# A change to a kernel

A Trainium2 kernel in raw Bass. Each change is traced through the code before it is run; then its result is given, and at the end why.

## The inputs

From the reference program:

~~~python
D_MODEL = 2048
BATCH = 1
SEQ = 256
DEPTH = 1
HEAD_DIM = 128
N_HEADS_SB = (D_MODEL // HEAD_DIM) // 2
N_HEADS_DSA = (D_MODEL // HEAD_DIM) - N_HEADS_SB
SB_WIDTH = N_HEADS_SB * HEAD_DIM
DSA_WIDTH = N_HEADS_DSA * HEAD_DIM
IDX_HEADS = 16
IDX_DIM = 64
TOPK_MAX = 256
ROPE_THETA = 500000.0
ROPE_FRACTION = 4
D_FF = 5504
CONV_WIDTH = 3
Q_BLOCK = 128
EPS = 1e-6
NEG_BIG = -1e30
COL_SIZES = (
    SB_WIDTH, SB_WIDTH, SB_WIDTH,
    DSA_WIDTH, HEAD_DIM, HEAD_DIM,
    IDX_HEADS * IDX_DIM, IDX_DIM,
    IDX_HEADS,
)
IN_COLS = sum(COL_SIZES)
SPLIT_POINTS = tuple(int(v) for v in np.cumsum(COL_SIZES)[:-1])
_first_inputs = first_inputs
_narrow_inputs = first_inputs
DEPTH_2 = 2
CHUNK = 64
A_HEADS = 6
A_DIM = A_HEADS * HEAD_DIM
B_HEADS = 6
B_Q_LORA = 512
B_KV_LORA = 256
B_NOPE = 128
B_ROPE = 64
B_V = 128
B_DIM = B_HEADS * B_V
ROPE_THETA_2 = 10000.0
C_HEADS = 4
C_QK = 64
C_V = 2 * C_QK
C_DIM = C_HEADS * C_V
REL_BUCKETS = 32
REL_MAX_DIST = 128
def setup_inputs(seed=0):
    out = dict(first_inputs(seed))
    for name, value in second_inputs(seed + 1).items():
        if name != "x":
            out[name + "_2"] = value
    return out
def setup_inputs(seed=0):
    import zlib
    import numpy as np
    out = dict(_drawn_inputs(seed))
    spreads = {}
    factors = {'norm_g_2': 8.0,
     'b_forget_2': 4.833,
     'mla_q_norm_g_2': 8.0,
     'w_uq_2': 4.701,
     'mla_kv_norm_g_2': 8.0,
     'w_ukv_2': 3.452,
     'lambda_q1_2': 8.0,
     'lambda_k1_2': 8.0,
     'lambda_q2_2': 64.0,
     'lambda_k2_2': 64.0,
     'diff_subln_g_2': 8.0,
     'rel_bias_2': 2.907,
     'final_norm_g_2': 8.795}
    for name, (base, spread) in spreads.items():
        noise = np.random.default_rng([zlib.crc32(name.encode()), seed]).standard_normal(out[name].shape)
        drawn = base * np.exp(spread * noise) if base else spread * noise
        out[name] = __import__('jax').numpy.asarray(drawn.astype(out[name].dtype))
    for name, factor in factors.items():
        out[name] = (out[name] * factor).astype(out[name].dtype)
    return out
~~~

## The kernel

This version passes the check below. Parts that the changes do not touch are left out, as marked.

~~~python
from contextlib import ExitStack
import numpy as np
import concourse.bass as bass
from concourse import mybir
F32 = mybir.dt.float32
F32R = mybir.dt.float32r
I32 = mybir.dt.int32
ALU = mybir.AluOpType
ACT = mybir.ActivationFunctionType
AX = mybir.AxisListType
P = 128
T = 256
# ... lines 13 to 68 left out
def build_program(nc, x, c, positions, w_ada, b_ada, norm1_g, w_in, sb_norm_g, dsa_norm_g, w_out, norm2_g,
# ... lines 70 to 76 left out
    with ctx:
# ... lines 78 to 98 left out
        PS = ctx.enter_context(nc.psum_tensor("PS", [P, 8, 512], F32))
        sems = {}
        def S(name):
            if name not in sems:
                sems[name] = ctx.enter_context(nc.semaphore(name))
            return sems[name]
# ... lines 105 to 250 left out
        def three_terms(pe, parts, hi_at, lo_at, first, last):
            def term(part, k, start=False, stop=False):
                bank, o, lh, ll, wh, wl, *stationary = part
# ... lines 254 to 258 left out
            for part in parts:
                term(part, 0, start=first and part[0] not in seen)
                seen.add(part[0])
                term(part, 1)
            pe.wait_ge(S("lo_done"), lo_at)
            left = [part[0] for part in parts]
            for part in parts:
                left.remove(part[0])
                mm = term(part, 2, stop=last and part[0] not in left)
# ... lines 268 to 316 left out
        def ada_reduce(pe, u, bank=7):
# ... lines 318 to 346 left out
        def ada_out(dve, u, bank=7):
# ... lines 348 to 357 left out
        def ada_kts(part, s8):
            if part == 3:
                return range(12 + s8, 13 + s8) if s8 < 4 else range(0)
            return range(4 * part + s8 // 2, 4 * part + s8 // 2 + s8 % 2)
# ... lines 362 to 364 left out
        def chunk_sp(sp, ph, it, par, n=None, ada=None):
# ... lines 366 to 407 left out
        def first_hooks(who, prep, lead=3):
# ... lines 409 to 419 left out
        def head_sp(sp, i):
            c, s = HEAD[i]
            slot_sp(sp, first_pieces[c], prod["w_in"].g0 + i, s)
        def head_hi(act, q):
            hi(act, prod["w_in"].g0 + q // 2, 0, 4, q % 2, 2 * 496)
        def head_lo(dve, q):
            lo(dve, prod["w_in"].g0 + q // 2, 0, q % 2, 2 * 496)
# ... lines 427 to 503 left out
        def piece_pe(pe, pc, after, stat=None):
# ... lines 505 to 939 left out
        def prep_w_in(who, tally):
            def go(eng, kp):
                if who == "pe":
                    if kp < 7:
                        ge(eng, S("h_dve"), kp)
# ... lines 945 to 954 left out
        def prep_x(who, l, scale, tally):
            x0 = 8 + 8 * l
            def go(eng, kp):
                if who == "pe":
                    eng.wait_ge(S("x_add"), x0 + 2 * (kp // 2 + 1))
                    if kp in (2, 3):
                        eng.wait_ge(S("h_dve"), tally.at("ts") - 1)
# ... lines 962 to 975 left out
        def late_x(who, prep, add=None):
# ... lines 977 to 982 left out
        def turn_split(eng, who, kp, tally, src, scale, bias, bank=None, ft=None, dst=None):
# ... lines 984 to 986 left out
            if who == "pe":
                if bank is None:
                    ge(eng, S("h_dve"), t0 - 3)
# ... lines 990 to 996 left out
            if who == "dve":
# ... lines 998 to 1004 left out
                op.then_inc(S("h_dve"), 1)
            elif who == "act":
                eng.wait_ge(S("h_dve"), t0 + 1)
# ... lines 1008 to 1011 left out
        def input_norm(who, l, tally, chain=None):
# ... lines 1013 to 1037 left out
            def bias_pe(eng):
                eng.wait_ge(S("rel_in"), 32)
                eng.wait_ge(S("h_dve"), tally.at("ts"))
# ... lines 1041 to 1059 left out
        def turn(eng, who, jobs, tally, bank=None):
# ... lines 1061 to 1222 left out
        def rope(eng, chain, view, start, heads, pitch, off, half, cos, sin, tmp):
            def part(o):
# ... lines 1225 to 1228 left out
            x1, x2 = part(0), part(half)
# ... lines 1230 to 1342 left out
        def run_up(eng, who, prep, stat=None, tally=None):
# ... lines 1344 to 1397 left out
            for i in range(2):
                for part in range(4):
                    pair(i * 4 + (part + 1), (0, 1), ada=(i + 10, part))
# ... lines 1401 to 1560 left out
        def ix_dve(dve, gi, part, chain):
# ... lines 1562 to 1566 left out
            for i in heads[part * half:(part + 1) * half]:
# ... lines 1568 to 1576 left out
            if part:
# ... lines 1578 to 1648 left out
        def block1_beside(eng, who, tally, chain=None):
# ... lines 1650 to 1662 left out
            for gi in range(len(IXG)):
# ... lines 1664 to 1668 left out
                else:
                    for part in range(2):
                        at(t + 4 + part, lambda e, gi=gi, part=part: ix_dve(e, gi, part, chain))
# ... lines 1672 to 1805 left out
        def part(col, per, t, hf, r=slice(0, P)):
# ... lines 1807 to 1811 left out
        def fox_jobs(l):
# ... lines 1813 to 1823 left out
            return [dict(qk=lambda hf, i=i: [(part(AQ, 6, i, hf), upto(AQ, 6, 6 + i, hf))],
# ... lines 1825 to 1837 left out
        def diff_jobs(l):
            jobs = []
            for i in range(4):
                for s in range(2):
                    r = slice(64 * s, 64 * s + 64)
                    job = dict(qk=lambda hf, i=i, r=r: [(part(CQ, 4, i, hf, r), upto(CQ, 4, 4 + i, hf, r))],
# ... lines 1844 to 1893 left out
        def block2_beside(eng, who, l, tally, chain=None):
# ... lines 1895 to 1905 left out
            for part, t in (("act", 21), ("dve", 22), ("act_scale", 23), ("pe", 24)):
                if part.startswith(who):
                    at(t, lambda part=part: latent_norm(eng, part, l, tally, chain))
# ... lines 1909 to 1946 left out
        def scale_row(eng, who, l, tally):
            if who == "pe":
                eng.wait_ge(S("osc_diag"), l + 1)
                eng.wait_ge(S("h_dve"), tally.at("ts"))
# ... lines 1951 to 1954 left out
                eng.wait_ge(S("osc_row"), l + 1)
        def rope_q(dve, l, chain):
            evicted(dve, pieces[l][6])
            rp = CST[:, C_ROPE:C_ROPE + P].rearrange("p (h i) -> p h i", h=2)
            rope(dve, chain, QR, 0, 6, 64, 0, 32, rp[:, :, 0:32], rp[:, :, 32:64], WK[:, 0:1536])\
                .then_inc(S("rope_q"), 1)
        def block2_tail(eng, who, l, tally, chain=None):
            def go(e, kt):
                if who == "dve" and kt == 2:
                    diff_scale(e, l, chain)
                for k in range(2):
                    if kt == (4 if who == "pe" else 7) + k:
                        if who == "pe" and k == 0:
                            e.wait_ge(S("dn_out"), l + 1)
                        turn(e, who, [merged2_turns(l)[k]], tally, 7)
            return go
        def att2_turns_b():
            return [(lambda j, h: QR[:, h, j * P:(j + 1) * P], tiles(QR, 0, P, 2), 2, None),
                    (lambda j, h: QR[:, h, T:T + P], tiles(QR, T, P, 1), 1, None),
                    (lambda j, h: KXv[:, h, :], tiles(KXv, 0, P, 1), 1, None)]
        def merged2_turns(l):
            return [(lambda j, h, k=k: b2(h, CQ + (2 * k + j) * P),
                     MT[:, 12 + 2 * k:14 + 2 * k, :].rearrange("p j (h x) -> p j h x", h=2), 2,
                     [SUBC[:, l:l + 1]] * 2) for k in range(2)]
        def merged2(kt):
            return AD[:, 1024 + kt * T:1024 + (kt + 1) * T] if isinstance(kt, int) else \
                AD[:, bass.ds(kt * T + 1024, T)]
        def ffn_src(kt):
            return BIG[:, kt * T:(kt + 1) * T] if isinstance(kt, int) else BIG[:, bass.ds(kt * T, T)]
        def merged1_src(kt):
            return merged1(kt)
        def latent_split(eng, who, l, kp, tally):
            col = lambda kt: BCQ + kt * P
            sc = lambda kt: (PV[:, V_MQ + 4 * l + kt:V_MQ + 4 * l + kt + 1] if kt < 4 else
                             PV[:, V_MK + 2 * l + kt - 4:V_MK + 2 * l + kt - 3])
            turn_split(eng, who, kp, tally, lambda j, h: b2(h, col(2 * kp + j)), sc, None,
                       dst=tuple(t[:, kp * 512:(kp + 1) * 512] for t in (LATHI, LATLO)))
        def latent_norm(eng, part, l, tally, chain=None):
            at = [0, 512, 1024, 1280]
            parts = [(b2(h, c, n), WK[:, at[i]:at[i] + n])
                     for i, (c, n, h) in enumerate(((BCQ, 512, 0), (BCQ, 512, 1), (BCKV, 256, 0), (BCKV, 256, 1)))]
            if part == "act":
                evicted(eng, pieces[l][1])
            if part in ("act", "dve", "pe"):
                k = rms(eng, part, parts, [512, 512, 256, 256], tally, chain)
            if part == "act_scale":
                eng.wait_ge(S("rm_r"), tally.at("rm"))
                for h in range(2):
                    op = eng.activation(b2(h, BCQ, 512), b2(h, BCQ, 512), ACT.Copy, scale=ST[:, 24 + h:25 + h])
                op.then_inc(S("ln_act"), 1)
            elif part == "dve":
                for h in range(2):
                    op = eng.tensor_scalar(b2(h, BCKV, 256), b2(h, BCKV, 256), ST[:, 26 + h:27 + h], None, ALU.mult)
                op.then_inc(S("ln_dve"), 1)
            elif part == "pe":
                eng.wait_ge(S("ln_act"), l + 1)
                eng.wait_ge(S("ln_dve"), l + 1)
        def diff_stats(eng, who, l, tally, chain=None):
            parts = [(b2(h, CQ + i * P), WK[:, (4 * h + i) * P:(4 * h + i + 1) * P]) for h in range(2) for i in range(4)]
            rms(eng, who, parts, [P] * 8, tally, chain)
        def diff_scale(dve, l, chain):
            for h in range(2):
                v = b2(h, CQ, 512).rearrange("p (a x) -> p a x", a=4)
                op = dve.tensor_tensor(v, v, ST[:, 24 + 4 * h:28 + 4 * h].unsqueeze(2).broadcast_to((P, 4, P)),
                                       ALU.mult)
            chain(op)
            evicted(dve, pieces[l][-1])
            for h in range(2):
                op = dve.tensor_tensor(b2(h, CQ, 512), b2(h, CQ, 512), b2(h, CG, 512), ALU.mult)
            op.then_inc(S("dn_out"), 1)
        WEV1 = prod["w_in"].c0 + 11
        NSET, NLATE = 11, 12
        block = ctx.enter_context(nc.Block())
        @block.sync
        def _(sp):
            ty = Tally()
            sp.dma_start(TR0[:, 0:16], c.rearrange("a (p k) -> p (a k)", p=P)).then_inc(S("c_in"), 16)
            for u in range(4):
                for kt in range(KT):
                    ada_load(sp, u, kt)
# ... lines 2035 to 2042 stand in the diff
            head_sp(sp, 10)
            head_sp(sp, 11)
            for m in range(4):
                ada_load(sp, *mac_of(m))
            block1_input(sp, "sp", None)
            gate_row_out(sp, "sp", 0)
            def gate1_in(sp, i):
                if i == 7:
                    sp.wait_ge(S("ds_full"), 4)
                    for half in range(2):
                        gate_row_in(sp, 0, half, GROW1[half])
            kout(sp, "sp", "w_out", w_out[0], 16, None, ty, macs=MAC_OUT, order=W_OUT_ORDER, early=gate1_in)
            run_up(sp, "sp", None)
            for i in range(4):
                down_load(sp, i)
            sp.wait_ge(S("ada_red"), 12)
            gate_row_out(sp, "sp", 1)
            for half in range(2):
                gate_row_in(sp, 1, half, GROW2[half])
            sp.wait_ge(S("rel_w"), 16)
            sp.dma_start(AD[:, 1024:1024 + D], final_norm_g.rearrange("(a n) -> a n", a=1).broadcast_to((P, D)))\
              .then_inc(S("fin_in"), 16)
            ra = rel_dram.ap()
            toeplitz = bass.AP(tensor=ra.tensor, offset=0, ap=[[1, P], [REL, 4], [1, T]])
            sp.dma_start(AD[:, 3072:4096].rearrange("p (a k) -> p a k", a=4), toeplitz).then_inc(S("rel_in"), 16)
            sp.dma_start(AD[:, 4096:4096 + P], table[:, C_FLIP:C_FLIP + P]).then_inc(S("rel_in"), 16)
            kout(sp, "sp", "w_down", w_down[0], FT, None, ty, ahead=range(4))
            for l in range(2):
                block2_input(sp, "sp", l)
                kout(sp, "sp", f"w_out_2{l}", w_out_2[l], 16, None, ty)
            sp.wait_ge(S("st_hi"), 16 + 2 * FT + 32 + 17)
            sp.dma_start(WK[:, 0:D], final_norm_g_2.rearrange("(a n) -> a n", a=1).broadcast_to((P, D)))\
              .then_inc(S("fin_in"), 16)
            for h, o, by_act, by_dve in ((0, 0, 1, 0), (0, 1024, 2, 1), (1, 1024, 2, 3), (1, 0, 3, 3)):
                sp.wait_ge(S("y_act"), by_act)
                ge(sp, S("y_dve"), by_dve)
                sp.dma_start(out[0, h * P:(h + 1) * P, o:o + 1024], Xv[:, h, o:o + 1024]).then_inc(S("y_out"), 16)
            sp.wait_ge(S("y_out"), 64)
        @block.scalar
        def _(act):
            ty = Tally()
            chain = Chain(act, S("act_chain"))
            act.wait_ge(S("c_in"), 16)
            act.activation(TR0[:, 32:48], TR0[:, 0:16], ACT.Exp, scale=-1.0).then_inc(S("c_exp"), 1)
            rows = BIG[:, 2 * D:2 * D + 6 * P].rearrange("p (t x) -> p t x", t=6)
            act.dma_start(CST[:, :], table[:, 0:C_W]).then_inc(S("set_in"), 16)
            o = 0
            for vec, n in ((norm1_g[0], 16), (sb_norm_g[0], 8), (dsa_norm_g[0], 8), (norm2_g[0], 16),
                           (norm_g_2.rearrange("l n -> (l n)"), 32), (mla_q_norm_g_2.rearrange("l n -> (l n)"), 8),
                           (mla_kv_norm_g_2.rearrange("l n -> (l n)"), 4),
                           (diff_subln_g_2.rearrange("l n -> (l n)"), 2), (final_norm_g, 16)):
                act.dma_start(rows[o:o + n, 0, :], vec.rearrange("(r x) -> r x", x=P)).then_inc(S("set_in"), 16)
                o += n
            act.dma_start(rows[0:96, 5, :], b_ada[0].rearrange("(r x) -> r x", x=P)).then_inc(S("set_in"), 16)
            act.wait_ge(S("x_in"), 32)
            prep_norm(act, "act", ty, chain)
            with nc.allow_non_contiguous_dma(reason="256 positions"):
                act.dma_start(TR0[:, 16:18].bitcast(I32), positions.rearrange("a (h p) -> p (a h)", p=P))\
                  .then_inc(S("set_late"), 16)
            act.dma_start(rows[0:2 * FT, 1, :], conv_b[0].rearrange("(r x) -> r x", x=P)).then_inc(S("set_late"), 16)
            for i in range(3):
                act.dma_start(rows[0:2 * FT, 2 + i, :], conv_w[0, i].rearrange("(r x) -> r x", x=P))\
                  .then_inc(S("set_late"), 16)
            for i, v in enumerate((lambda_q1_2, lambda_k1_2, lambda_q2_2, lambda_k2_2)):
                act.dma_start(WK[0:1, 1536 + i * P:1536 + (i + 1) * P], v.rearrange("l n -> (l n)").rearrange("(a n) -> a n", a=1))\
                  .then_inc(S("set_late"), 16)
            act.dma_start(TR0[0:32, 20:24], rel_bias_2).then_inc(S("set_late"), 16)
            act.dma_start(WK[0:32, 2304:2304 + REL], onehot).then_inc(S("set_late"), 16)
            act.dma_start(BFG, b_forget_2.rearrange("l n -> (l n)").rearrange("(a n) -> a n", a=1)
# ... lines 2112 to 2118 stand in the diff
                        act.activation(TRIG[:, 1], TR0[:, 48:96].rearrange("p (h i) -> p h i", h=2), ACT.Sin)
                        act.activation(TRIG[:, 0], TR0[:, 96:144].rearrange("p (h i) -> p h i", h=2), ACT.Sin)\
# ... lines 2121 to 2129 stand in the diff
            block1_input(act, "act", block1_beside(act, "act", ty))
            stick_breaking_start(act, "act", ty)
            kout(act, "act", "w_out", w_out[0], 16, merged1_src, ty, order=W_OUT_ORDER, ahead=(0, 1, 8, 9),
                 early=stick_breaking_rest(act, "act", ty), wait=stick_breaking_rows("act"),
                 beside=lambda e, kt: rms_x_squares(e, 0, 0, b1_junk) if kt == 8 else None)
            up_hi(act, 0)
            up_hi(act, 1)
            prep_norm(act, "act", ty, chain, x0=0, before_scale=lambda e: (up_hi(e, 2), up_hi(e, 3)))
            act.wait_ge(S("scol"), 5)
            run_up(act, "act", prep_turn("act", None, None, ty))
            prep = prep_x("act", 0, None, ty)
            kout(act, "act", "w_down", w_down[0], FT, ffn_src, ty, ahead=(0, 1),
                 wait=lambda e, kt: e.wait_ge(S("ff_out"), kt // 2 + 1), beside=early_x("act", 0, prep, None))
            for l in range(2):
                block2_input(act, "act", l, first=late_x("act", prep), second=input_norm("act", l, ty, chain),
                             beside=block2_beside(act, "act", l, ty))
                turned(act, ty)
                out2_start(act, "act", l, ty)
                prep = prep_x("act", 1, None, ty)
                kout(act, "act", f"w_out_2{l}", w_out_2[l], 16, merged2, ty, beside=early_x("act", 1, prep, None) if l == 0
                     else lambda e, kt: (rms_x_squares(e, 24, 0, xn_junk), ty.add("rm_sq", 4)) if kt == 8 else None,
                     early=block2_tail(act, "act", l, ty), ahead=(0, 1, 2), split_ahead=(0, 1),
                     wait=lambda e, kt, l=l: turned(e, ty) if kt == 12 else
                     e.wait_ge(S("gated2"), 2 * l + 1 + kt // 6) if kt in (0, 6) else None)
            final_tail(act, "act", ty)
        @block.vector
        def _(dve):
            ty = Tally()
            chain = Chain(dve, S("dve_chain"))
            dve.wait_ge(S("c_exp"), 1)
            e = TR0[:, 32:48]
            chain(dve.tensor_scalar(e, e, 1.0, None, ALU.add))
            chain(dve.reciprocal(e, e))
            dve.tensor_tensor(CS, TR0[:, 0:16], e, ALU.mult).then_inc(S("c_silu"), 1)
            dve.wait_ge(S("c_silu"), 1)
            dve.wait_ge(S("x_in"), 32)
            prep_norm(dve, "dve", ty, chain)
            dve.wait_ge(S("set_in"), 16 * NSET)
            dve.wait_ge(S("par_mm"), 1)
            dve.tensor_copy(PV[:, 0:V_CB], PS[:, 6, 0:V_CB])
            dve.tensor_copy(BADA[:, :], PS[:, 4, 384:480]).then_inc(S("par_out"), 1)
            dve.wait_ge(S("par_out"), 1)
            def later_parameters():
                dve.wait_ge(S("set_late"), 16 * NLATE)
                dve.wait_ge(S("par_mm"), 2)
                dve.tensor_copy(PV[:, V_CB:V_W], PS[:, 5, 0:V_W - V_CB])
                dve.tensor_scalar(WK[0:4, 1024:1024 + REL], PS[0:4, 4, 0:REL], 8.0, None, ALU.mult)\
                   .then_inc(S("rel_t"), 1)
                dve.tensor_tensor(PV[:, V_NG:V_NG + 16], PV[:, V_NG:V_NG + 16], PV[:, V_FN:V_FN + 16], ALU.mult)
                for l in range(2):
                    op = dve.tensor_scalar(SUBC[:, l:l + 1], PV[:, V_SL + l:V_SL + l + 1], 1.0 - LAM0[l], None, ALU.mult)
                chain(op)
            def angles():
                ang = TR0[:, 48:96].rearrange("p (h i) -> p h i", h=2)
                rnd = TR0[:, 96:144].rearrange("p (h i) -> p h i", h=2)
                pos = TR0[:, 18:20]
                chain(dve.tensor_copy(pos, TR0[:, 16:18].bitcast(I32)))
                for h in range(2):
                    op = dve.tensor_scalar(ang[:, h], CST[:, C_INV:C_INV + 24], pos[:, h:h + 1], None, ALU.mult)
                chain(op)
                chain(dve.tensor_scalar(rnd, ang, float(1 / (2 * np.pi)), 12582912.0, ALU.mult, ALU.add))
                chain(dve.tensor_scalar(rnd, rnd, 12582912.0, None, ALU.subtract))
                two_pi, parts = 2 * np.pi, []
                for bits in (5, 16, 40):
                    part = float(np.float32(np.floor(two_pi * 2.0 ** bits) / 2.0 ** bits)) if bits < 40 else float(two_pi)
                    parts.append(part)
                    two_pi -= part
                for part in parts:
                    chain(dve.scalar_tensor_tensor(ang, rnd, -part, ang, ALU.mult, ALU.add))
                chain(dve.tensor_scalar(ang, ang, 3.1415925, -3.1415925, ALU.min, ALU.max))
                chain(dve.scalar_tensor_tensor(rnd, ang, -1.0, ang, ALU.mult, ALU.max))
                dve.tensor_scalar(rnd, rnd, -1.0, float(np.pi / 2), ALU.mult, ALU.add).then_inc(S("ang"), 1)
                for l in range(2):
                    for z in range(2):
                        q, k = (WK[0:1, 1536 + (2 * z + s) * P + 64 * l:1600 + (2 * z + s) * P + 64 * l] for s in range(2))
                        o = q
                        op = dve.tensor_tensor_reduce(o, q, k, 1.0, 0.0, ALU.mult, ALU.add,
                                                      TR0[0:1, 144 + 2 * z + l:145 + 2 * z + l])
                op.then_inc(S("lam_dot"), 1)
            def lambdas():
                dve.wait_ge(S("lam_exp"), 1)
                chain(dve.tensor_tensor(TR0[0:1, 28:30], TR0[0:1, 26:28], TR0[0:1, 24:26], ALU.subtract))
                for l in range(2):
                    op = dve.tensor_scalar(TR0[0:1, 28 + l:29 + l], TR0[0:1, 28 + l:29 + l], LAM0[l], None, ALU.subtract)
                op.then_inc(S("lam_row"), 1)
            prep = prep_w_in("dve", ty)
            for s in range(4):
                for q in range(max(6 * s - 2, 0), 6 * s):
                    head_lo(dve, q)
# ... lines 2219 to 2227 stand in the diff
                ada_out(dve, s)
                dve.wait_ge(S("ada_out"), s + 1)
                dve.scalar_tensor_tensor(SCOL[:, 4 * s:4 * s + 4], MODC[:, 16 + 4 * s:20 + 4 * s], 1.0,
                                         PV[:, V_N1 + 4 * s:V_N1 + 4 * s + 4], ALU.add, ALU.mult).then_inc(S("scol"), 1)
# ... lines 2232 to 2238 stand in the diff
            for q in (22, 23):
                head_lo(dve, q)
                head_mac(dve, q)
            dve.wait_ge(S("rel_w"), 16)
            block1_input(dve, "dve", block1_beside(dve, "dve", ty, chain))
            stick_breaking_start(dve, "dve", ty)
            def add_out(e, kt):
                if kt == 1:
                    kout_add(e, "dve", "w_out", 16, 0, ty, True, GROW1, 32)
                if kt == 6:
                    ada_out(e, 8, 1)
            kout(dve, "dve", "w_out", w_out[0], 16, merged1_src, ty, macs=MAC_OUT, beside=add_out, order=W_OUT_ORDER,
                 ahead=(0, 8, 9), early=stick_breaking_rest(dve, "dve", ty, chain), wait=stick_breaking_rows("dve"))
            kout_add(dve, "dve", "w_out", 16, 1, ty, True, GROW1, 32, own_last=True, between=lambda e: up_lo(e, 0))
            ada_out(dve, 9, 2)
            dve.wait_ge(S("ada_out"), 10)
            dve.scalar_tensor_tensor(SCOL, MODC[:, 64:80], 1.0, PV[:, V_N2:V_N2 + 16], ALU.add, ALU.mult)\
               .then_inc(S("scol"), 1)
            dve.wait_ge(S("scol"), 5)
            dve.wait_ge(S("x_add"), 8)
            prep_norm(dve, "dve", ty, chain, x0=0)
            run_up(dve, "dve", prep_turn("dve", lambda kt: SCOL[:, kt:kt + 1], lambda kt: MODC[:, 48 + kt:49 + kt], ty),
                   stat=ty.at("ts"))
            ffn_dve_gate(dve, 21, 1)
            prep = prep_x("dve", 0, lambda kt: PV[:, V_NG + kt:V_NG + kt + 1], ty)
            kout(dve, "dve", "w_down", w_down[0], FT, ffn_src, ty, ahead=(0,),
                 beside=early_x("dve", 0, prep, lambda e: kout_add(e, "dve", "w_down", FT, 0, ty, True, GROW2)))
            add = lambda e: kout_add(e, "dve", "w_down", FT, 1, ty, True, GROW2)
            def gains(i):
                if i == 0:
                    dve.wait_ge(S("fin_in"), 32)
                final_gain(dve, i % 2, i // 2, ty.add("rm_sq"), ty)
            for l in range(2):
                block2_input(dve, "dve", l, first=late_x("dve", prep, add), second=input_norm("dve", l, ty, chain),
                             beside=block2_beside(dve, "dve", l, ty, chain))
                out2_start(dve, "dve", l, ty, chain)
                prep = prep_x("dve", 1, lambda kt: PV[:, V_NG + 16 + kt:V_NG + 17 + kt], ty)
                first = lambda e, l=l: kout_add(e, "dve", f"w_out_2{l}", 16, 0, ty, False)
                add = lambda e, l=l: kout_add(e, "dve", f"w_out_2{l}", 16, 1, ty, False)
                kout(dve, "dve", f"w_out_2{l}", w_out_2[l], 16, merged2, ty, beside=early_x("dve", 1, prep, first) if l == 0
                     else lambda e, kt, first=first: first(e) if kt == 1 else gains(kt - 10) if 10 <= kt < 14 else None,
                     early=block2_tail(dve, "dve", l, ty, chain), ahead=(0, 1), split_ahead=(0, 1))
            final_tail(dve, "dve", ty, chain)
        @block.gpsimd
        def _(pool):
            ty = Tally()
            chain = Chain(pool, S("pool_chain"))
            pool.memset(KX[:, :], 0.0).then_inc(S("kx_zero"), 1)
            prep = prep_turn("pool", None, None, ty)
            for kp in range(8):
                prep(pool, kp)
            for z in range(2):
                kout_add(pool, "pool", "w_out", 16, z, ty, True, own_last=z == 1)
            run_up(pool, "pool", prep, stat=ty.at("ts"), tally=ty)
            kout_add(pool, "pool", "w_down", FT, 0, ty, True)
            for l in range(2):
                prep = prep_x("pool", l, None, ty)
                for kp in range(8):
                    if kp == 4 and l == 0:
                        kout_add(pool, "pool", "w_down", FT, 1, ty, True)
                    prep(pool, kp)
                for kp in range(3):
                    latent_split(pool, "pool", l, kp, ty)
                rp = CST[:, C_ROPE:C_ROPE + P].rearrange("p (h i) -> p h i", h=2)
                evicted(pool, pieces[l][1])
                chain(rope(pool, chain, B2, BKR, 1, 64, 0, 32, rp[:, :, 0:32], rp[:, :, 32:64], WK[:, 1536:1792]))
                for z in range(2):
                    op = pool.tensor_copy(KXv[:, :, 64 * z:64 * z + 64], B2[:, :, BKR:BKR + 64])
                op.then_inc(S("rope_k"), 1)
                pool.wait_ge(S("sm_o_out"), outputs(8 + 20 * l + 12))
                pool.wait_ge(S("silu"), 6 * l + 3)
                pool.tensor_tensor(AD[:, 1024:2560], tiles2(AQ, 6, 0, 6), tiles2(AG, 6, 0, 6), ALU.mult).then_inc(S("gated2"), 1)
                pool.wait_ge(S("silu"), 6 * l + 6)
                pool.tensor_tensor(AD[:, 2560:4096].rearrange("p (z n) -> p z n", z=2), B2[:, :, BCQ:BCQ + 768],
                                   tiles2(AG, 6, 6, 6).rearrange("p (z n) -> p z n", z=2), ALU.mult).then_inc(S("gated2"), 1)
        @block.tensor
        def _(pe):
            ty = Tally()
            for kt in range(8):
                ada_matvec(pe, 0, kt)
            pe.wait_ge(S("set_in"), 16 * NSET)
            rows = BIG[:, 2 * D:2 * D + 6 * P].rearrange("p (t x) -> p t x", t=6)
            pe.transpose(PS[:, 6, 0:V_CB], rows[0:V_CB, 0, :], CST[0:V_CB, C_ID:C_ID + V_CB])
            pe.transpose(PS[:, 4, 384:480], rows[0:96, 5, :], CST[0:96, C_ID:C_ID + 96]).then_inc(S("par_mm"), 1)
            for kt in range(8, 13):
                ada_matvec(pe, 0, kt)
            prep_norm(pe, "pe", ty)
            normed(pe, 2)
            pe.wait_ge(S("par_out"), 1)
            prep = prep_w_in("pe", ty)
            def later_parameters():
                pe.wait_ge(S("set_late"), 16 * NLATE)
                for i in range(4):
                    pe.transpose(PS[:, 5, 86 * i:86 * i + 86], rows[0:86, i + 1, :], CST[0:86, C_ID:C_ID + 86])
                pe.matmul(PS[0:4, 4, 0:REL], TR0[0:32, 20:24], WK[0:32, 2304:2304 + REL], start=True, stop=True)\
                  .then_inc(S("par_mm"), 1)
            prep(pe, 0)
            for kt in range(13, KT):
                ada_matvec(pe, 0, kt)
            ada_columns(pe, 0)
            for s in range(4):
                prep(pe, 2 * s + 1)
                for i in range(6):
                    head_pe(pe, 6 * s + i)
                    if s == 0 and i == 1:
# ... lines 2344 to 2358 stand in the diff
            block1_input(pe, "pe", block1_beside(pe, "pe", ty))
            stick_breaking_start(pe, "pe", ty)
            def reduce_8(e, kt):
                if kt == 4:
                    e.wait_ge(S("x_gated"), 4)
                    ada_reduce(e, 8, 1)
            kout(pe, "pe", "w_out", w_out[0], 16, None, ty, beside=reduce_8, order=W_OUT_ORDER,
                 early=stick_breaking_rest(pe, "pe", ty))
            ada_reduce(pe, 9, 2)
            keep_busy(pe, 3, 9)
            pe.wait_ge(S("ada_out"), 10)
            prep_norm(pe, "pe", ty)
            normed(pe, 3)
            run_up(pe, "pe", prep_turn("pe", None, None, ty), stat=ty.at("ts"))
            keep_busy(pe, 7, 5)
            pe.wait_ge(S("ff_conv"), UPN)
            stat = ty.at("ts")
            prep = prep_x("pe", 0, None, ty)
            kout(pe, "pe", "w_down", w_down[0], FT, None, ty, beside=early_x("pe", 0, prep, None))
            for l in range(2):
                base = ty.at("ts") + 4
                block2_input(pe, "pe", l, first=late_x("pe", prep), second=input_norm("pe", l, ty),
                             beside=block2_beside(pe, "pe", l, ty), stat=stat, lat_stat=lambda base=base: base)
                stat = ty.at("ts")
                prep = prep_x("pe", 1, None, ty)
                kout(pe, "pe", f"w_out_2{l}", w_out_2[l], 16, None, ty, second=lambda e: turned(e, ty),
                     beside=early_x("pe", 1, prep, None) if l == 0 else None, early=block2_tail(pe, "pe", l, ty),
                     first_banks=(lambda e, l=l: evicted(e, pieces[l][-1]), lambda e, l=l: evicted(e, pieces[l][-2])),
                     final=l == 1)
_NAMES = ["x", "c", "positions", "w_ada", "b_ada", "norm1_g", "w_in", "sb_norm_g", "dsa_norm_g", "w_out", "norm2_g",
          "w_up", "conv_w", "conv_b", "w_down", "final_norm_g", "norm_g_2", "w_in_2", "b_forget_2", "mla_q_norm_g_2",
          "w_uq_2", "mla_kv_norm_g_2", "w_ukv_2", "lambda_q1_2", "lambda_k1_2", "lambda_q2_2", "lambda_k2_2",
          "diff_subln_g_2", "rel_bias_2", "w_out_2", "final_norm_g_2"]
def kernel(**inputs):
    import concourse.bacc as bacc
    from concourse.bass_utils import run_bass_kernel_spmd
    nc = bacc.Bacc("TRN2", target_bir_lowering=False, num_devices=1)
    table, onehot = constants()
    arrays = {name: np.ascontiguousarray(inputs[name]) for name in _NAMES}
    arrays["table"], arrays["onehot"] = table, onehot
    args = {name: nc.dram_tensor(name, a.shape, mybir.dt.from_np(a.dtype), kind="ExternalInput").ap()
            for name, a in arrays.items()}
    args["out"] = nc.dram_tensor("out", (1, T, D), F32, kind="ExternalOutput").ap()
    build_program(nc, **args)
    result = run_bass_kernel_spmd(nc, [arrays], core_ids=[0])
    return result.results[0]["out"]
~~~

## The check

Each version is built for the chip and then run in the instruction-level simulator with its race detector on. The run must end, and the outputs must be finite and agree with the reference within bounds. A version can fail by a data race, a semaphore race, a deadlock, NaN or inf, wrong values, a read of memory that it has not written, or a refusal by the build. The simulator fills memory that was never written with NaN and refuses most reads of bytes that still belong to an earlier tile.

## Change 1, to the kernel above

~~~diff
--- before.py
+++ after.py
@@ -2035,8 +2035,10 @@
                     if u == 0 and kt in (1, 4):
                         h = kt // 4
                         sp.dma_start(Xv[:, h, :], x[0, h * P:(h + 1) * P, :]).then_inc(S("x_in"), 16)
-                    if kt == 9 or kt in (12, 15) and u < 3:
-                        head_sp(sp, 3 * u + kt // 3 - 3)
+                    if u and kt in (2, 7):
+                        head_sp(sp, 3 * u - (2 if kt == 2 else 1))
+                    if kt == 15:
+                        head_sp(sp, 3 * u)
                     if u == 2 and kt == 8:
                         sp.wait_ge(S("rel_t"), 1)
                         sp.dma_start(rel_dram.ap(), WK[0:4, 1024:1024 + REL]).then_inc(S("rel_w"), 16)
@@ -2112,7 +2114,7 @@
                          .broadcast_to((P, 12))).then_inc(S("set_late"), 16)
             prep = prep_w_in("act", ty)
             for s in range(4):
-                for q in range(max(6 * s - 2, 0), 6 * s + 2):
+                for q in range(max(6 * s - 2, 0), 6 * s + 1):
                     head_hi(act, q)
                     if q == 5:
                         act.wait_ge(S("ang"), 1)
@@ -2121,9 +2123,11 @@
                            .then_inc(S("trig"), 1)
                         act.wait_ge(S("lam_dot"), 1)
                         act.activation(TR0[0:1, 24:28], TR0[0:1, 144:148], ACT.Exp).then_inc(S("lam_exp"), 1)
-                for z in range(2):
-                    prep(act, 2 * s + z)
-                    head_hi(act, 6 * s + 2 + z)
+                prep(act, 2 * s)
+                head_hi(act, 6 * s + 1)
+                prep(act, 2 * s + 1)
+                for q in (6 * s + 2, 6 * s + 3):
+                    head_hi(act, q)
             for q in (22, 23):
                 head_hi(act, q)
             head_out(act, 0)
@@ -2219,9 +2223,7 @@
                 if s == 1:
                     angles()
                     lambdas()
-                for q in range(6 * s, 6 * s + 2):
-                    head_lo(dve, q)
-                if s == 1:
+                if s == 2:
                     dve.wait_ge(S("lam_mm"), 1)
                     dve.tensor_copy(NLAM, PS[:, 6, 480:482]).then_inc(S("lam_out"), 1)
                 ada_rows(dve, s)
@@ -2232,7 +2234,9 @@
                 dve.wait_ge(S("scol"), s + 1)
                 for z in range(2):
                     prep(dve, 2 * s + z)
-                    head_lo(dve, 6 * s + 2 + z)
+                    head_lo(dve, 6 * s + z)
+                for q in (6 * s + 2, 6 * s + 3):
+                    head_lo(dve, q)
                 if s == 0:
                     later_parameters()
             head_mac(dve, 21)
@@ -2344,15 +2348,17 @@
                         later_parameters()
                     if s == 0 and i == 3:
                         pe.wait_ge(S("rel_t"), 1)
+                    if s == 1 and i == 3:
                         pe.wait_ge(S("lam_row"), 1)
-                        pe.wait_ge(S("h_dve"), 2)
+                        pe.wait_ge(S("h_dve"), 4)
                         pe.matmul(PS[:, 6, 480:482], ones[0:1, :], TR0[0:1, 28:30], start=True, stop=True)\
                           .then_inc(S("lam_mm"), 1)
                         pe.wait_ge(S("lam_out"), 1)
-                    if s < 3 and i < 4:
-                        if i == 3:
-                            prep(pe, 2 * s + 2)
-                        for kt in range(4 * i, 4 * i + 4):
+                    if s < 3 and i == 3:
+                        prep(pe, 2 * s + 2)
+                    if s < 3 and i in (0, 2, 3, 4):
+                        part = max(i - 1, 0)
+                        for kt in range(4 * part, 4 * part + 4):
                             ada_matvec(pe, s + 1, kt)
                     if s < 3 and i == 4:
                         ada_columns(pe, s + 1)
~~~

### Trace

1. Hunks, in order.
   - SP: moves the `head_sp` calls for pieces 0..9 among the `ada_load(sp, u, kt)` calls. It touches the w_in slots and the SP issue order.
   - ACT, first part: the leading `head_hi` range ends at `6*s+1` instead of `6*s+2`.
   - ACT, second part: the order becomes prep(2s), hi(6s+1), prep(2s+1), hi(6s+2), hi(6s+3).
   - DVE, first part: drops lo(6s), lo(6s+1) ahead of `ada_rows`. The `NLAM` copy out of `PS[:, 6, 480:482]` moves from s=1 to s=2 (semaphores `lam_mm`, `lam_out`).
   - DVE, second part: prep(2s+z) is followed by lo(6s+z), then lo(6s+2), lo(6s+3).
   - PE: the lambda matmul moves from s=0,i=3 to s=1,i=3, with `h_dve` wait 4 for 2. `ada_matvec` groups move from i=0,1,2,3 to i=0,2,3,4.

2. SP coverage. u=0 issues piece 0 at kt 15. u=1 issues 3-2=1 at kt 2, 2 at kt 7, 3 at kt 15. u=2 issues 4, 5, 6, and u=3 issues 7, 8, 9. Then `head_sp(sp, 10)` and `(11)` follow. Each piece 0..11 is issued once, ascending, so slot and count order is kept.

3. ACT coverage. s=0: 0; 1; 2, 3. s=1: 4, 5, 6; 7; 8, 9. s=2: 10, 11, 12; 13; 14, 15. s=3: 16, 17, 18; 19; 20, 21. Then 22, 23. DVE: s=0 gives 0, 1, 2, 3; s=1 gives 4, 5, then 6, 7, 8, 9; s=3 ends at 21; then 22, 23. Both are ascending with no gap or repeat, so cumulative counts keep their meaning. `head_mac(dve, 21)` still follows lo(21).

4. PE matvec coverage. `part = max(i - 1, 0)` gives i=0→0, 2→1, 3→2, 4→3, hence kt 0-3, 4-7, 8-11, 12-15. `ada_columns(pe, s + 1)` at i==4 stands after the last group. Complete.

5. Can the later loads starve PE? Piece 0 comes after `ada_load(0,15)`. PE runs matvecs 13..15 of u=0 before any `head_pe`, and the printed path to them does not need piece 0.
   - s=0: `head_pe(2)` needs piece 1, issued after ada (1,2); matvecs (1,0..3) already ran at i=0. `head_pe(4)` needs piece 2, after ada (1,7); matvecs to (1,11) ran at i=3. `head_pe(6)` needs piece 3, after (1,15), consumed at s=0,i=4.
   - s=1: `head_pe(8)` needs piece 4, after (2,2); (2,0..3) ran.
   - s=2: `head_pe(16)` needs piece 8, after (3,7); (3,0..11) ran. s=3 needs piece 9 first, after (3,15), consumed at s=2,i=4.
   No ring depth makes a cycle with these loads.

6. SP also waits `rel_t` at u=2, kt=8. DVE raises it at the end of s=0, after lo(2), lo(3) and `par_mm` 2. Those need piece 1 and PE's `later_parameters` at i=1. None depends on u=2, so this closes.

7. Do ACT and DVE lock at q==5? ACT issues hi(5), then waits `ang`. DVE at s=1 does lo(4), lo(5), then `angles()`, needing hi(5) only. `lambdas()` waits `lam_exp`, which ACT gives after `lam_dot`, before hi(6). No wait looks forward.

8. Inner alternation: DVE lo(6s+1) needs hi(6s+1), which ACT now issues after prep(2s). ACT prep(2s) can wait for DVE prep(2s), which stands before lo(6s) on DVE. Thus DVE prep(2s) → ACT prep(2s) → hi(6s+1) → lo(6s+1). The edge runs forward.

9. Does the moved lambda exchange deadlock? PE at s=1 finishes `head_pe(9)`, waits `lam_row` 1 (DVE, early in s=1) and `h_dve` 4. Preps 0..3 give 4: PE issued prep(2) at s=0,i=3 and prep(3) at the head of s=1. DVE needs `ada_columns(pe, 1)`, issued at s=0,i=4, before its prep(2). So 4 arrives.
   PE then raises `lam_mm` and waits `lam_out`. DVE reaches the copy at s=2 after lo(10), lo(11). Those need piece 5, issued after ada (2,7); PE ran (2,0..7) at i=0 and 2, before the wait. ACT issues hi(10), hi(11) after preps 2, 3, with no need of PE prep(4). The converted data runs two halves past the last consumed (11 against 9); the old exchange let DVE reach lo(7) with PE past 3. The look-ahead shrinks, so buffering that held four holds two.

10. Bank 6 at the lambda matmul. The Trainium skill's PSUM page says `first_mm` clears bits over the whole bank on the written quadrants, and that two engines on one bank and quadrant collide. Which bank prep uses is left out. DVE's reads for preps 0..3 are closed by `h_dve` 4. Might ACT still read prep 3? Previously `lam_row` followed ACT's preps 0, 1 through the q==5 code; now `lam_row` precedes ACT's preps 2, 3. That link is lost, but `head_pe(9)` needs hi(9), which ACT issues after prep(act, 3), and the ACT queue is strict FIFO. Prep(4) is issued by PE only after `lam_out` 1. Thus the `NLAM` read is fenced on both sides.

11. Is an accumulation group cut? The open ada group (u=2, kt 0..7 now; u=1, kt 0..11 before) would suffer if it lived in bank 6. Its bank is left out; the `ada_out` default is 7, and nothing printed ties the row bank to u. Head accumulators were open at the old place too. Printed lines show no new overlap.

12. Banks 4 and 5 in `later_parameters`: PE writes them at s=0,i=1 after `head_pe(1)`, which needs lo(1), now following DVE prep(1). DVE reads them before `rel_t`; PE still waits `rel_t` before prep(2). The moved matvecs leave fewer writes in that window (4..7 only, formerly 4..11).

13. Lifetime of `TR0[0:1, 28:30]`: written by `lambdas()`, read one section later, so `ada_rows(1)`, `ada_out(1)` and preps 2, 3 intervene. Those bodies are left out; no printed write to columns 28:30 intervenes. `NLAM` is ready before `block1_input`.

14. Matvec restart: (s+1,0) at i=0 follows `head_pe(6s)`, needing lo(6s), which DVE now issues after `ada_rows` and `ada_out` of s. This order is tighter than before.

15. Weighing: every count matches and every wait has an earlier producer. The riskiest access is the bank 6 matmul at s=1, closed by `h_dve` 4, by hi(9) behind ACT prep 3, and by `lam_out`. The remaining doubt is in the hidden banks and scratch areas. The forecast is a pass.

Verdict before the run: it passes the check (chance of passing: 83 in 100).

### Result

The version passed the check. It also gave the right result on a Trainium2 chip.

## Why change 1 passed

A near version failed with a data race:

~~~text
PsumBankConflict: PSUM bank conflict (core 0): PE WRITE(PS) and the earlier DVE READ(PS) both use PSUM bank 4, partitions 0-31, and nothing orders them: the earlier instruction is DVE instruction #32 and engine PE is only synchronized with DVE instructions through #30.
Prior Instruction I-4663 : DVE TensorScalarPtr out=[dt.float32@WK_set+1024:[[3072, 4], [1, 383]]] in=[dt.float32@PS_set+2048:[[4096, 4], [1, 383]], 8] op0=AluOpType.mult reverse0=False op1=AluOpType.bypass reverse1=False apply_transpose=False is_tensor_scalar_addr=False is_scalar_tensor_tensor=False is_tensor_tensor_scan=False negate_second_output=False  update:S[rel_t]++1
[cut]
~~~

From that version to this one:

~~~diff
--- before.py
+++ after.py
@@ -2347,6 +2347,7 @@
                     if s == 0 and i == 1:
                         later_parameters()
+                    if s == 0 and i == 3:
+                        pe.wait_ge(S("rel_t"), 1)
                     if s == 1 and i == 3:
-                        pe.wait_ge(S("rel_t"), 1)
                         pe.wait_ge(S("lam_row"), 1)
                         pe.wait_ge(S("h_dve"), 4)
~~~

The easiest place to break is PSUM bank 4. In `later_parameters()` PE writes `PS[0:4, 4, 0:REL]` at s=0, i=1, and DVE reads it in the multiply by 8.0 that raises `rel_t`. The diff splits a block that held four waits: `lam_row`, `h_dve` and `lam_out` move to s=1, i=3 with the matmul, while `pe.wait_ge(S("rel_t"), 1)` stays at s=0, i=3, just before `prep(pe, 2)`.

The near version moved that wait to s=1 as well. Its message names the DVE read exactly: it reads `PS_set+2048` (4 × 512, bank 4), writes `WK_set+1024` and updates `rel_t`. PE was synchronized with DVE only through #30, and the read is #32. The PE write is not identified. Restoring the wait at s=0 is the whole difference between the two versions.

The deciding rule comes from the message and agrees with the Trainium skill's PSUM page: TensorE and VectorE accesses to one bank and quadrant must be ordered, whatever the address. Here the read covers partitions 0 to 3, in quadrant 0.

The moved bank 6 matmul has its own order: `h_dve` 4 for DVE, `head_pe(9)` behind ACT's prep 3, and `lam_out` before PE continues.

The trace in hindsight. The forecast was right. Step 12 decided it: "PE still waits rel_t before prep(2)" is the line whose move made the near version fail. Its window recounts correctly: matvecs 4..7 now, 4..11 before. Step 15 ranked bank 6 above bank 4, although the near run failed on bank 4. Steps 10, 11 and 13 rested on left-out lines: prep's banks, the ada row bank and the bodies between the write and read of `TR0[0:1, 28:30]`. The pass settles these for the simulator's checks, and the chip run gave the right result. The trace named no second fault.

To carry over. When a block of waits is split and part of it moves later, check for each wait which PSUM bank read it protects and whether the next write to that bank still follows it. A wait grouped with others may guard a different bank from the one the moved instruction uses.
